# A change to a kernel

A Trainium2 kernel in raw Bass. Each change is traced through the code before it is run; then its result is given, and at the end why.

## The inputs

From the reference program:

~~~python
D_MODEL = 1024
BATCH = 1
SEQ = 512
DEPTH = 2
N_A_LAYERS = DEPTH // 2
N_B_LAYERS = DEPTH - N_A_LAYERS
FOX_HEADS = 16
FOX_HEAD_DIM = D_MODEL // FOX_HEADS
FOX_WIDTH = FOX_HEADS * FOX_HEAD_DIM
FOX_IN_COLS = 3 * FOX_WIDTH + FOX_HEADS
MLA_HEADS = 8
QK_NOPE_DIM = 128
QK_ROPE_DIM = 64
V_HEAD_DIM = 128
Q_LORA_RANK = 384
KV_LORA_RANK = 256
ROPE_BASE = 10000.0
D_FF = 4 * D_MODEL
Q_BLOCK = 128
EPS = 1e-6
DEPTH_2 = 1
N_BRANCH = 4
MIX = D_MODEL // 4
ML_HEADS = 4
ML_DH = MIX // ML_HEADS
ML_CHUNK = 64
GLA_HEADS = 4
GLA_DH = MIX // GLA_HEADS
GLA_RANK = 16
GLA_TAU = 16.0
GLA_CHUNK = 16
CONF_WIDTH = 31
SC_WIDTH = 3
FFN_WIDTH = 3
FFN_HIDDEN = ((8 * D_MODEL // 3 + 255) // 256) * 256
IN_WIDTH = sum(w for _, w in IN_SPLITS)
_drawn_inputs = setup_inputs
def setup_inputs(seed=0):
    out = dict(first_inputs(seed))
    for name, value in second_inputs(seed + 1).items():
        if name != "x":
            out[name + "_2"] = value
    return out
def setup_inputs(seed=0):
    import zlib
    import numpy as np
    out = dict(_drawn_inputs(seed))
    spreads = {}
    factors = {'norm_mix_g': 3.139,
     'kv_norm_g': 8.0,
     'mla_kv_a_norm_g': 7.94,
     'mla_q_a_norm_g': 8.0,
     'tm_post_g_2': 3.706,
     'cm_pre_g_2': 2.943,
     'cm_post_g_2': 4.022,
     'ml_i_bias_2': 64.0,
     'ml_f_bias_2': 51.592,
     'ml_norm_g_2': 8.0,
     'gla_a_bias_2': 6.506,
     'gla_norm_g_2': 8.0,
     'conf_dw_b_2': 8.0,
     'conf_ln_g_2': 8.0,
     'conf_ln_b_2': 44.5,
     'conf_out_b_2': 30.17,
     'merge_gate_b_2': 8.0}
    for name, (base, spread) in spreads.items():
        noise = np.random.default_rng([zlib.crc32(name.encode()), seed]).standard_normal(out[name].shape)
        drawn = base * np.exp(spread * noise) if base else spread * noise
        out[name] = __import__('jax').numpy.asarray(drawn.astype(out[name].dtype))
    for name, factor in factors.items():
        out[name] = (out[name] * factor).astype(out[name].dtype)
    return out
~~~

## The kernel

This version passes the check below. Parts that the changes do not touch are left out, as marked.

~~~python
from contextlib import ExitStack
import numpy as np
import concourse.bass as bass
from concourse import mybir
F32 = mybir.dt.float32
F32R = mybir.dt.float32r
BF16 = mybir.dt.bfloat16
I32 = mybir.dt.int32
ACT = mybir.ActivationFunctionType
ALU = mybir.AluOpType
AX_X = mybir.AxisListType.X
P = 128
T = 512
D = 1024
KT = D // P
PANEL = KT * P
QB = T // P
# ... lines 18 to 29 left out
QKT = Q_RANK // P
# ... lines 31 to 37 left out
DH = MIX // HEADS
# ... lines 39 to 45 left out
HID = ((8 * D // 3 + 255) // 256) * 256
# ... lines 47 to 55 left out
RUNS = (
    ("qkv", 3 * FOX_PAIRS), ("fox_out", KT), ("ff_a", 2 * FF_CHUNKS * KT), ("low", QKT + KVKT + 1),
    ("mla", 2 * MLA_HEADS), ("mla_out", KT), ("ff_b", 2 * FF_CHUNKS * KT), ("mix_in", N_MIX_IN),
    ("merge", (BRANCHES + 1) * KT), ("w_o", KT), ("ffn2", 2 * HID_T + 3 * KT),
)
PANEL0, at = {}, 0
for _name, _n in RUNS:
# ... lines 63 to 69 stand in the diff
LAST = 4
HALVES = [slice(h * T // 2, (h + 1) * T // 2) for h in range(2)]
FF_ORDER = (("u", 0), ("u", 1), ("d", 0), ("u", 2), ("d", 1), ("u", 3), ("d", 2), ("d", 3))
FFN2_ORDER = (("u", 0), ("u", 1), ("d", 0), ("u", 2), ("d", 1), ("d", 2))
VEC_COLS = (
# ... lines 75 to 79 left out
    ("fox_bf", 1), ("ml_bi", 1), ("ml_bf", 1), ("eps", 1), ("eps2", 1), ("one", 1),
)
VEC, at = {}, 0
# ... lines 83 to 86 left out
def panels(w):
    k, n = w.shape
    return w.reshape(k // P, P, n // P, P).transpose(2, 1, 0, 3).reshape(-1)
def one_panel(w):
    k, n = w.shape
    return w.reshape(k // P, P, n).transpose(1, 0, 2).reshape(-1)
def lay_out(i):
# ... lines 94 to 102 left out
    def ffn(layer):
        up, down = f["ffn_w_up"][layer], f["ffn_w_down"][layer]
# ... lines 105 to 110 left out
    s.append(panels(np.concatenate([w, swapped], axis=1)))
# ... lines 112 to 122 left out
    at = 8 * MIX + 2 * HEADS
# ... lines 124 to 130 left out
    for half in range(2):
        s.append(one_panel(narrow[half * D // 2:(half + 1) * D // 2]))
    gla = np.concatenate([gla[:, 3 * MIX:], gla[:, :3 * MIX]], axis=1)
    for part in (conf, sc, ml, gla):
        s.append(panels(part))
    def gate_panels(j):
        for b in range(BRANCHES):
            s.append(one_panel(gate[:, b * D + j * P:b * D + (j + 1) * P]))
    gate_panels(0)
    for j in range(KT):
        cols = slice(j * P, (j + 1) * P)
        if j + 1 < KT:
            gate_panels(j + 1)
        branch = [f[n][0][:, cols] for n in ("w_ml_out_2", "w_gla_out_2", "w_conf_out_2", "w_sc_out_2")]
# ... lines 145 to 155 stand in the diff
                s.append(panels(up[:, j * P:(j + 1) * P]))
                s.append(panels(up[:, HID + j * P:HID + (j + 1) * P]))
        else:
            s.append(panels(down[first[c] * P:first[c + 1] * P]))
    out["wstream"] = np.concatenate(s)
    out["wsmall"] = one_panel(w_f).reshape(P, -1)
    out["ada"] = np.ascontiguousarray(f["ada_w_2"][0].T)
    out["gla_a2"] = np.ascontiguousarray(f["gla_w_a2_2"][0])
    out["cvec"] = np.ascontiguousarray(f["c_2"])
    out["xT"] = np.ascontiguousarray(f["x"][0].T.reshape(KT, P, T).transpose(1, 0, 2)).reshape(P, KT * T)
    v = np.zeros((P, N_VEC), np.float32)
    def put(name, x):
        x = np.asarray(x).reshape(-1)
# ... lines 169 to 205 left out
class Steps:
    def __init__(self, sem):
        self.sem, self.count, self.moved = sem, 0, 0
    def mark(self, ins):
        ins.then_inc(self.sem, 1)
        self.count += 1
        return self.moved + self.count
# ... lines 213 to 219 left out
def program(nc, d, out, crow):
    with ExitStack() as ctx:
        def sb(name, shape, dt=F32):
            return ctx.enter_context(nc.sbuf_tensor(name, shape, dt))
        def sem(name):
            return ctx.enter_context(nc.semaphore(name))
        x = sb("x", [P, KT, T])
        b_hi = [sb(f"b_hi{i}", [P, KT, T], F32R) for i in range(3)]
        with nc.sbuf_tensor("early", [P, KT, T], F32) as early:
# ... lines 229 to 235 left out
        ident = sb("ident", [P, P])
        mask_q = sb("mask_q", [P, P])
        ident_b, mask_b = sb("ident_b", [P, P], BF16), sb("mask_b", [P, P], BF16)
        mean_sq = sb("mean_sq", [P, P])
        small = sb("small", [P, 64])
# ... lines 241 to 243 left out
        bank = [ctx.enter_context(nc.psum_tensor(f"bank{i}", [P, T], F32)) for i in range(8)]
        acc = bank[0:2]
        s_bank = bank[2:5]
        t_bank = bank[5:7]
        c_bank = bank[7]
        def ar(i, n=1):
            return arena[:, i:i + n, :].rearrange("p a t -> p (a t)")
        def col(name, k=0):
            return vec[:, VEC[name] + k:VEC[name] + k + 1]
        rstd, ssum = ar(0), ar(2)
        sq = [ar(3), ar(4)]
        eps = col("eps")
# ... lines 256 to 324 left out
        early_gate = [early[:, i, :] for i in range(EARLY)]
# ... lines 326 to 332 left out
        def gate_at(j, m, b):
            return early_gate[BRANCHES * j + b] if isinstance(j, int) and j < 2 else gate[m][b]
# ... lines 335 to 343 stand in the diff
        up_bank = acc + s_bank[0:2]
        last_bank = acc + s_bank[0:2]
# ... lines 346 to 349 left out
        rmin, rsum, rinv = small[:, 0:8], small[:, 8:16], small[:, 16:24]
        P_AT = [P * i * (i + 1) // 2 for i in range(QB)]
        FOX_PARTS = (((3, 0),), ((2, 0), (0, 3 * P)), ((1, 0),))
        TURNS = ((0,), (1, 3), (2,))
        T_AT = [0, P * QB, 2 * P * QB, P * (2 * QB - 1)]
# ... lines 355 to 362 left out
        prep_hi, prep_lo = sem("prep_hi"), sem("prep_lo")
        norm_sum, norm_rstd, root_ln = sem("norm_sum"), sem("norm_rstd"), sem("root_ln")
# ... lines 365 to 380 left out
        u_out, u_sum, xu_sum, mix_mean = (sem(n) for n in ("u_out", "u_sum", "xu_sum", "mix_mean"))
        x_sq, x_sum, res_sq, res_sum, gain_step = (sem(n) for n in ("x_sq", "x_sum", "res_sq", "res_sum", "gain_step"))
# ... lines 383 to 397 left out
        gw_set, gs_ready, gs_read, kd_turned, kd_read = (
            sem(n) for n in ("gw_set", "gs_ready", "gs_read", "kd_turned", "kd_read"))
# ... lines 400 to 405 stand in the diff
        N_CONST2 = 6
        TILES = {name: n for name, n in RUNS}
        TILES["mla"], TILES["merge"] = 4 * MLA_HEADS, 2 * BRANCHES * KT
        TILE0, before = {}, 0
        for name, _ in RUNS:
            TILE0[name] = before
            before += TILES[name]
        FREE0 = dict(TILE0, w_o=TILE0["mix_in"], ffn2=TILE0["mix_in"] + KT)
# ... lines 414 to 416 left out
        PREP0 = {"fox": 0, "ff_a": KT, "mla": 2 * KT, "cq": 3 * KT, "ckv": 3 * KT + QKT,
# ... lines 418 to 421 left out
        NORM = {"fox": 0, "ff_a": 1, "mla": 2, "cq": 3, "ckv": 4, "ff_b": 5, "x2": 6,
# ... lines 423 to 425 left out
        FFN2_STEPS, first = [], 0
# ... lines 427 to 436 left out
        def _(sp):
# ... lines 438 to 449 left out
            sp.dma_start(ident[:], d["ident"]).then_inc(const_in, 16)
# ... lines 451 to 495 left out
        def _(pool):
            pool.memset(fz[1], 1.0).then_inc(ones_set, 1)
            pool.memset(mean_sq[:], 1.0 / D).then_inc(ones_set, 1)
# ... lines 499 to 516 left out
            pool.wait_ge(hid_lo, HID0["ffn2"])
# ... lines 518 to 525 left out
                pool.memset(conf_pad[:, i * CONF_PAD:i * CONF_PAD + CONF_W - 1], 0.0).then_inc(pads_set, 1)
                pool.memset(sc_pad[:, i * SC_PAD:i * SC_PAD + SC_W - 1], 0.0).then_inc(pads_set, 1)
# ... lines 528 to 533 stand in the diff
                for k in range(n):
                    if before_k is not None:
# ... lines 536 to 542 left out
            def panel_ready(g):
                pe.wait_ge(w_lo_done, g + 1)
# ... lines 545 to 547 left out
            def tile(g, t, slot, buf, n=KT, before_k=None, free=None):
                panel_ready(g)
                bank_free(t if free is None else free)
                products(acc[slot][:], slot, n, lambda k: b_hi[buf][:, k, :],
                         lambda k: b_lo[buf][:, k, :], 0, P, before_k=before_k).then_inc(mm_done, 1)
            def begin(run, p, buf, k0, k1):
# ... lines 554 to 556 left out
                for k in range(k0, k1):
# ... lines 558 to 562 left out
                    last = nc.tensor.matmul(dst, wlo, b_hi[buf][:, k, :], start=False, stop=(k == KT - 1),
                                            skip_group_check=True)
                if k1 == KT:
                    last.then_inc(mm_done, 1)
            def segment(run, first, n, buf, lead=None, before_k=None, depth=KT, begun=False):
                g0, t0, f0 = PANEL0[run] + first, TILE0[run] + first, FREE0[run] + first
# ... lines 569 to 578 left out
            def ready_k(base):
                return lambda k: pe.wait_ge(prep_lo, base + k + 1)
            def sum_squares(norm, prepared, squares=ssum):
                pe.wait_ge(prep_lo, prepared)
                if norm == "fox":
                    pe.wait_ge(ones_set, 2)
                else:
                    pe.wait_ge(norm_rstd, NORM[norm])
                    pe.wait_ge(ctx_lo, CTX0["mla"] + (MLA_HEADS if NORM[norm] >= NORM["ff_b"] else 0))
                nc.tensor.matmul(c_bank[:], mean_sq[:], squares, start=True, stop=True).then_inc(norm_sum, 1)
            def logits(n, m):
                for u, rows in enumerate(((3,), (2,), (1, 0))):
                    if not (isinstance(n, int) and n == 0):
                        pe.wait_ge(p_exp, 3 * n + (u - 2))
                    for qb in rows:
# ... lines 594 to 597 left out
                        nc.tensor.matmul(dst, qa[m][0][:, q], ka[m][0][:, 0:w], start=(qb != 0), stop=False,
                                         skip_group_check=True)
                        nc.tensor.matmul(dst, qa[m][1][:, q], k_rope[:, 0:w], start=False, stop=False,
                                         skip_group_check=True)
# ... lines 602 to 637 left out
            def forget_gates():
                pe.wait_ge(const_in, 16 * N_CONST)
                pe.wait_ge(ws_lo_done, 1)
                for k in range(KT):
                    hi, lo = ws_hi[:, k * FOX_HEADS:(k + 1) * FOX_HEADS], ws_lo[:, k * FOX_HEADS:(k + 1) * FOX_HEADS]
                    dst = s_bank[0][0:FOX_HEADS, :]
                    nc.tensor.matmul(dst, hi, b_hi[0][:, k, :], start=(k == 0), stop=False)
                    nc.tensor.matmul(dst, hi, b_lo[0][:, k, :], start=False, stop=False)
                    last = nc.tensor.matmul(dst, lo, b_hi[0][:, k, :], start=False, stop=(k == KT - 1))
                last.then_inc(f_mm, 1)
# ... lines 648 to 662 left out
            def pair_context(a, vm, c_end):
                pe.wait_ge(t_free, c_end)
                for kb in range(QB):
                    w = T - P * kb
                    for h in range(2):
                        rows = slice(FOX_DH * h, FOX_DH * (h + 1))
                        last = nc.tensor.matmul(c_bank[rows, P * kb:T],
                                                v_tok[vm][:, P * kb + FOX_DH * h:P * kb + FOX_DH * (h + 1)],
                                                probs_t[h][:, T_AT[kb]:T_AT[kb] + w], start=(kb == 0), stop=(kb == QB - 1),
                                                skip_group_check=True)
# ... lines 673 to 757 left out
            g0, t0 = PANEL0["low"], TILE0["low"]
# ... lines 759 to 826 left out
            for f in range(KT):
# ... lines 828 to 834 left out
                last = nc.tensor.matmul(s_bank[2][:], narrow_hi[half][:, n], b_lo[0][:, f, :], start=False, stop=(f == KT - 1),
                                        skip_group_check=True)
                if f % (KT // 2) == KT // 2 - 1:
                    last.then_inc(mm_done, 1)
                last = nc.tensor.matmul(acc[0][:], early_hi[0][:, w], b_lo[0][:, f, :], start=False, stop=(f == KT - 1),
                                        skip_group_check=True)
# ... lines 841 to 902 left out
            def floors(c):
                pe.wait_ge(den_abs, c + 1)
                pe.wait_ge(row_em, 1)
                for m in range(2):
                    rows = slice(DH * m, DH * (m + 1))
                    at = P * (2 * c + m)
                    last = nc.tensor.matmul(head_bank[1 - m][rows, :], sel[:, at:at + DH], row_b, start=True, stop=True,
                                            skip_group_check=True)
# ... lines 911 to 947 left out
            g0, t0 = PANEL0["merge"], TILE0["merge"]
# ... lines 949 to 1059 left out
                merge_tile(2 * jj, 0)
                merge_tile(2 * jj + 1, 1)
# ... lines 1062 to 1076 stand in the diff
                    nc.tensor.matmul(up_bank[p][:], early_hi[p][:, w], b_hi[0][:, f, :], start=(f == 0), stop=False,
                                     skip_group_check=True)
                    nc.tensor.matmul(up_bank[p][:], early_lo[p][:, w], b_hi[0][:, f, :], start=False, stop=False,
                                     skip_group_check=True)
                def third(p, f):
                    ins = nc.tensor.matmul(up_bank[p][:], early_hi[p][:, f * P:(f + 1) * P], b_lo[0][:, f, :], start=False,
                                           stop=(f == KT - 1), skip_group_check=True)
                    if f == KT - 1:
                        ins.then_inc(mm_done, 1)
# ... lines 1086 to 1097 left out
                for s in range(2):
                    panel_ready(g0 + EARLY_W + s)
                    pe.wait_ge(acc_free, f0 + s + 1)
                    products(acc[s][:], s, KT, lambda k: b_hi[0][:, k, :], lambda k: b_lo[0][:, k, :], 0, P).then_inc(mm_done, 1)
                with pe.Fori(EARLY_W // 2 + 1, FFN2_CHUNKS[0]) as half:
                    for s in range(2):
                        tile(2 * half + (g0 + s), 2 * half + (TILE0["ffn2"] + s), s, 0, free=2 * half + (f0 + s))
# ... lines 1105 to 1113 left out
            def last_tile(p, h, lead=None):
# ... lines 1115 to 1122 left out
                for k in range(n):
# ... lines 1124 to 1129 left out
                    ins = nc.tensor.matmul(dst, last_lo[p][:, w], hi, start=False, stop=(k == n - 1))
                ins.then_inc(mm_done, 1)
            def last_sum(h):
                at = HALVES[h]
                pe.wait_ge(half_sum, (LAST - 1) * (h + 1))
                if h == 0:
                    pe.wait_ge(norm_rstd, NORM["ffn_y"])
                nc.tensor.matmul(c_bank[:, at], mean_sq[:], ssum[:, at], start=True, stop=False)
                pe.wait_ge(half_sq, LAST * (h + 1))
                nc.tensor.matmul(c_bank[:, at], mean_sq[:], sq[(LAST - 1) % 2][:, at], start=False, stop=True)\
                    .then_inc(norm_sum, 1)
# ... lines 1141 to 1146 left out
        def _(act):
            def split(half, slot, width, used, to=None):
                act.wait_ge(w_in[slot], 16 * half + 16)
                if used is not None:
                    act.wait_ge(mm_done, used)
                to = w_hi[slot][:, 0:width] if to is None else to
                nc.scalar.activation(to, w_raw[slot][:, 0:width], ACT.Copy).then_inc(w_hi_done, 1)
# ... lines 1154 to 1183 left out
            def prepare(np, src, tile_free, k, s, gain, dst, width=D):
# ... lines 1185 to 1188 left out
                for buf, at, g in zip(dst[0], dst[1], gain):
                    g_col = vec[:, bass.ds(k + VEC[g], 1)]
                    act.activation(b_hi[buf][:, bass.ds(k + at, 1), :].rearrange("p a t -> p (a t)"), src, ACT.Copy,
                                   scale=g_col)
# ... lines 1193 to 1198 left out
            def inverse_root(dst, mean, bias, done):
                act.wait_ge(root_ln, roots.mark(act.activation(dst, mean, ACT.Ln, bias=bias)))
                act.activation(dst, dst, ACT.Exp, scale=-0.5).then_inc(done, 1)
            def root(norm, dst=rstd, bias=eps):
                act.wait_ge(norm_sum, NORM[norm] + 1)
                inverse_root(dst, c_bank[:], bias, norm_rstd)
# ... lines 1205 to 1210 left out
            for k in range(KT):
                if k % (KT // X_PARTS) == 0:
                    act.wait_ge(x_in[k // (KT // X_PARTS)], 16)
                act.activation(b_hi[0][:, k, :], x[:, k, :], ACT.Copy, scale=col("mix_g0", k)).then_inc(prep_hi, 1)
                if k == 0:
                    act.wait_ge(w_first, 16)
                    act.activation(w_hi[0][:, 0:PANEL // 2], w_raw[0][:, 0:PANEL // 2], ACT.Copy).then_inc(first_hi, 1)
                if k == 1:
                    act.wait_ge(w_in[0], 16)
                    act.activation(w_hi[0][:, PANEL // 2:PANEL], w_raw[0][:, PANEL // 2:PANEL], ACT.Copy).then_inc(w_hi_done, 1)
            act.wait_ge(vec_in, 16)
            act.wait_ge(const_in, 16 * N_CONST)
            act.activation(ws_hi, ws_raw, ACT.Copy).then_inc(ws_hi_done, 1)
            for k in range(KT):
                if k >= 2:
                    act.wait_ge(start_sum, k - 1)
                act.activation(sq[k % 2], x[:, k, :], ACT.Square).then_inc(start_sq, 1)
# ... lines 1228 to 1241 left out
            def read_probs(n, m, c, par):
                if not (isinstance(n, int) and n < 2):
                    act.wait_ge(pv_done, n - 1)
                for u, (at, w) in enumerate(((0, T), (T, T), (2 * T, T // 2))):
                    act.wait_ge(t_ready, c + (u + 1))
                    act.activation(probs_t[m][:, at:at + w], t_bank[(par + u) % 2][:, 0:w], ACT.Copy).then_inc(t_free, 1)
            def read_values(m, c, par):
                act.wait_ge(t_ready, c + 1)
                act.activation(v_tok[m], t_bank[par][:], ACT.Copy).then_inc(t_free, 1)
# ... lines 1251 to 1262 left out
            def read_pair(a, units, c, bank):
                for i, (h, u) in enumerate(units):
# ... lines 1265 to 1268 left out
                    act.activation(probs_t[h][:, at:at + w], t_bank[(bank + i) % 2][:, 0:w], ACT.Copy).then_inc(t_free, 1)
            def fox_step(pp, m, attend=True, late=True):
# ... lines 1271 to 1273 left out
                def split_next(i):
                    split(3 * pp + (3 * m + i) // 2, (m + i) % 2, PANEL,
                          3 * p + (i - 1))
# ... lines 1277 to 1287 stand in the diff
                    read_values(o, c + 2 if late else 0, o if late else 0)
                    pair_exponentials(p - 1, o, 0)
                    split_next(2)
                if late:
                    read_pair(p - 2, ((1, 1), (1, 2)), c + 3, m)
                if attend:
# ... lines 1294 to 1296 left out
                if attend:
                    split_next(3)
# ... lines 1299 to 1322 left out
            def ffn(run, hid, before, norm, last_mid):
                for i, (what, c) in enumerate(FF_ORDER):
                    t0 = TILE0[run] + i * KT
                    def square(j, s, t0=t0, c=c):
# ... lines 1327 to 1332 left out
                        act.activation(b_hi[hid[c % 2]][:, bass.ds(j, 1), :].rearrange("p a t -> p (a t)"), ff_s[s],
                                       ACT.Copy).then_inc(sq_hi, 1)
# ... lines 1335 to 1341 left out
            def start(norm):
                root(norm)
                if norm == "ff_b":
# ... lines 1345 to 1347 left out
                    act.activation(final_w[:], final_w[:], ACT.Ln, bias=eps).then_inc(gain_step, 1)
                    act.wait_ge(gain_step, 2)
                    act.activation(final_w[:], final_w[:], ACT.Exp, scale=0.5).then_inc(gain_step, 1)
# ... lines 1351 to 1507 left out
            def denominators(c):
# ... lines 1509 to 1513 left out
                for m in range(2):
                    own_rows, sums = slice(DH * m, DH * (m + 1)), slice(DH * (1 - m), DH * (2 - m))
# ... lines 1516 to 1571 left out
            def keys_read(c):
                act.wait_ge(kd_turned, c + 1)
                act.activation(gla_b[c], s_bank[2][:], ACT.Copy).then_inc(kd_read, 1)
# ... lines 1575 to 1586 left out
            def gate_kept(n):
                act.wait_ge(mm_done, t0 + n + 1)
                j, b = n // BRANCHES, n % BRANCHES
                act.activation(early_gate[n], s_bank[n % 2][:], ACT.Identity, bias=col("gate_b", b * KT + j)).then_inc(gate_early, 1)
# ... lines 1591 to 1625 left out
            def gate_of(j, m, b):
                early = isinstance(j, int) and j < 2
                bank = s_bank[(BRANCHES * j + b) % 2] if early else gate_bank[b]
                act.wait_ge(mm_done, 8 * j + (t0 + b - 3))
                if not early:
# ... lines 1631 to 1633 left out
            def merged_high(j, m):
                act.wait_ge(merge_out, j + 1)
# ... lines 1636 to 1642 stand in the diff
                act.wait_ge(x_done, KT)
                act.activation(sq_x[m], x_tile(k), ACT.Square).then_inc(res_sq, 1)
            def merge_tile(j, jj, m):
                for p, used in enumerate((-8, -4, -3, -2, -1)):
                    i = 5 * m + p - 1
                    split(5 * jj + (half0 + i // 2), i % 2, PANEL, 8 * j + (t0 + used))
# ... lines 1649 to 1662 left out
            w_o_split(0, TILE0["w_o"] - BRANCHES)
            merged_high(KT - 2, 0)
            ready_root()
            def mixed(j):
                s, gain = j % 2, mod[:, 2 * KT + j:2 * KT + j + 1]
                act.wait_ge(prep_lo, j + (PREP0["mix_y"] - 1))
                act.wait_ge(mm_done, j + (TILE0["w_o"] + 1))
                act.activation(sq[s], acc[s][:], ACT.Square).then_inc(prep_hi, 1)
                act.activation(ar(y_at + j), acc[s][:], ACT.Copy, scale=gain).then_inc(u_out, 1)
                if j >= 2:
# ... lines 1673 to 1679 stand in the diff
            merged_high(KT - 1, 1)
            for k in range(KT - 2, KT):
                x_squares(k, k % 2)
# ... lines 1683 to 1708 stand in the diff
                    act.preload_act_table_set("silu_and_others")
            lead0 = lead1 = nothing
            for what, c, first in FFN2_STEPS:
                n, f0 = FFN2_CHUNKS[c], FREE0["ffn2"] + first
                hid_buf, hid0 = b_hi[1 + c % 2], HID0["ffn2"] + HID_AT[c]
                half0, t0 = (PANEL0["ffn2"] + first) // 2, TILE0["ffn2"] + first
                if what == "u":
                    def tap(j, is_v, t0=t0, hid_j=hid0 - HID0["ffn2"], last=2 * HID_T, bank=acc):
                        act.wait_ge(mm_done, 2 * j + (t0 + is_v + 1))
                        w_at = VEC["ffn_w"] + 2 * last + is_v * HID_T + hid_j
                        if not (isinstance(j, int) and j == 0 and hid_j == 0):
                            act.wait_ge(hid_lo if is_v else hid_out, j + (hid_j + (HID0["ffn2"] if is_v else 0)))
                        act.activation(hid_v if is_v else hid_a, bank[is_v][:], ACT.Copy,
                                       scale=vec[:, bass.ds(j + w_at, 1)]).then_inc(tap_last, 1)
# ... lines 1723 to 1770 left out
            def last_squares(p, h):
# ... lines 1772 to 1775 left out
                elif h == 0:
                    act.wait_ge(prep_lo, PREP0["ffn_y"] + KT - LAST - 1 + p)
# ... lines 1778 to 1796 left out
        def _(dve):
            steps = Steps(dve_step)
            def own(ins):
                dve.wait_ge(dve_step, steps.mark(ins))
            def split(half, slot, width=PANEL, early=None):
                dve.wait_ge(w_hi_done, 2 * half + (slot + 1))
                lo, hi = (w_lo[slot][:, 0:width], w_hi[slot][:, 0:width]) if early is None else early
                dve.tensor_tensor(lo, w_raw[slot][:, 0:width], hi.bitcast(F32), ALU.subtract).then_inc(w_lo_done, 1)
# ... lines 1805 to 1854 left out
            def root_set(norm):
                dve.wait_ge(norm_rstd, NORM[norm] + 1)
# ... lines 1857 to 1882 left out
            dve.tensor_tensor(ws_lo, ws_raw, ws_hi.bitcast(F32), ALU.subtract).then_inc(ws_lo_done, 1)
            for k in range(KT):
# ... lines 1885 to 1887 left out
                dve.tensor_tensor(ssum, ssum, sq[k % 2], ALU.add).then_inc(start_sum, 1)
# ... lines 1889 to 1911 left out
            def forget_gates():
                dve.wait_ge(f_mm, 1)
                z, s, a = fz[2], fz[3], fz[0]
                own(dve.tensor_tensor(s, s_bank[0][0:FOX_HEADS, :], rstd[0:FOX_HEADS, :], ALU.mult))
                own(dve.tensor_scalar(z, s, col("fox_bf")[0:FOX_HEADS, :], None, ALU.add))
                dve.scalar_tensor_tensor(s, z, -1.0, z, ALU.mult, ALU.max).then_inc(f_abs, 1)
            def sum_forget_gates():
                z, s, a = fz[2], fz[3], fz[0]
                dve.wait_ge(f_ln, 2)
                dve.wait_ge(ones_set, 2)
                own(dve.scalar_tensor_tensor(a, z, 0.0, s, ALU.min, ALU.subtract))
                dve.tensor_tensor_scan(z, fz[1], a, 0.0, ALU.mult, ALU.add).then_inc(f_cum, 1)
            def pair_rows(dst, t, slot, scale):
                dve.wait_ge(mm_done, t + 1)
                dve.scalar_tensor_tensor(dst, acc[slot][:], scale, rstd, ALU.mult, ALU.mult).then_inc(acc_free, 1)
            def pair_minima(a, m, part):
                for h in range(2):
# ... lines 1929 to 1931 left out
                    for qb, at in FOX_PARTS[part]:
                        w, c = P * (qb + 1), 4 * h + qb
                        last = dve.tensor_tensor_reduce(out=pair_probs[m][h][:, P_AT[qb]:P_AT[qb] + w], in0=src[:, at:at + w],
                                                        in1=c_row[m][h][:, 0:w], scale=1.0, scalar=3.0e38, op0=ALU.add,
                                                        op1=ALU.min, accum_out=rmin[:, c:c + 1])
                    last.then_inc(row_min, 1)
            def pair_normalise(a, m, h):
                dve.wait_ge(p_exp, 6 * a + (h + 5))
                own(dve.reciprocal(rinv[:, 4 * h:4 * h + 4], rsum[:, 4 * h:4 * h + 4]))
                for qb in range(QB):
# ... lines 1942 to 1944 left out
            def fox_step(pp, m, attend=True, late=True):
                p = 2 * pp + m
                if attend:
# ... lines 1948 to 1958 stand in the diff
                    dve.wait_ge(crow_in[1 - m], 32 * pp + 32 * m)
# ... lines 1960 to 1962 left out
                if attend:
# ... lines 1964 to 1967 left out
                if attend:
# ... lines 1969 to 1971 left out
                dve.wait_ge(mm_done, 3 * p + 3)
# ... lines 1973 to 1980 stand in the diff
                steps.enter(pp - 1, 4)
                fox_step(pp, 0)
                fox_step(pp, 1)
            steps.leave(FOX_PAIRS // 2 - 1)
# ... lines 1985 to 2007 left out
            def ffn(run, hid, evac, post, norm, last_post, beside):
                for i, (what, c) in enumerate(FF_ORDER):
                    t0 = TILE0[run] + i * KT
                    def relu(j, s, t0=t0, c=c):
# ... lines 2012 to 2015 left out
                        dve.scalar_tensor_tensor(ff_t[s], acc[s][:], 0.0, rstd, ALU.max, ALU.mult).then_inc(acc_free, 1)
                    def low(j, s, c=c):
                        n = j + (HID0[run] + c * KT)
                        dve.wait_ge(sq_hi, n + 1)
                        dve.tensor_tensor(b_tile(b_lo[hid[c % 2]], j), ff_s[s],
                                          b_tile(b_hi[hid[c % 2]], j).bitcast(F32), ALU.subtract).then_inc(hid_lo, 1)
# ... lines 2022 to 2166 left out
            def normed(n0, k, scale, row):
                if n0 + k >= 4:
                    dve.wait_ge(h_lo, n0 + k - 3)
                dve.scalar_tensor_tensor(mod_t[k % 4], x[:, k, :], mod[:, scale * KT + k:scale * KT + k + 1], row, ALU.mult, ALU.mult)\
                   .then_inc(h_tmp, 1)
# ... lines 2172 to 2205 left out
            def short(i):
# ... lines 2207 to 2211 left out
                for tap in range(1, SC_W):
                    ins = dve.scalar_tensor_tensor(sc_u[i], sc_pad[:, at + tap:at + tap + T], col("sc_w", 2 * tap + i),
# ... lines 2214 to 2304 left out
            def panels(first, last):
                for i in range(first, last):
                    split(half0 + i // 2, i % 2)
                    if i in beside:
                        beside[i]()
# ... lines 2310 to 2379 left out
            def branches(j, m):
                for b in range(BRANCHES):
# ... lines 2382 to 2385 left out
                    if b == 2:
                        bias = vec[:, bass.ds(j + VEC["conf_out_b"], 1)]
                        ins = dve.scalar_tensor_tensor(g, branch_bank[b][:], bias, g, ALU.add, ALU.mult)
                    else:
                        ins = dve.tensor_tensor(g, branch_bank[b][:], g, ALU.mult)
                    ins.then_inc(branch_read, 1)
# ... lines 2392 to 2400 left out
                dve.tensor_tensor(merged[m], merged[m], gate_at(j, m, 3), ALU.add).then_inc(merge_out, 1)
            def merged_low(j, m):
                dve.wait_ge(merge_hi, j + 1)
                dve.tensor_tensor(b_tile(b_lo[2], j), merged[m], b_tile(b_hi[2], j).bitcast(F32), ALU.subtract)\
                   .then_inc(merge_lo, 1)
            def x_sums(k, m):
                dve.wait_ge(res_sq, k + 1)
                if isinstance(k, int) and k == 0:
                    dve.tensor_copy(ssum_x, sq_x[m]).then_inc(res_sum, 1)
                else:
                    dve.wait_ge(res_sum, k)
                    dve.tensor_tensor(ssum_x, ssum_x, sq_x[m], ALU.add).then_inc(res_sum, 1)
# ... lines 2413 to 2424 left out
            with dve.Fori(2, KT // 2) as jj:
                steps.enter(jj - 2, 4)
                merge_tile(2 * jj, jj, 0)
                merge_tile(2 * jj + 1, jj, 1)
# ... lines 2429 to 2435 stand in the diff
            def keep(t0):
                def evac(j, s):
                    dve.wait_ge(mm_done, j + (t0 + 1))
                    dve.tensor_copy(y_tile(j), acc[s][:]).then_inc(acc_free, 1)
                return evac
            def mixed_sums(j):
                s = j % 2
# ... lines 2443 to 2450 stand in the diff
                product = steps.mark(dve.tensor_tensor(x_u, x[:, j, :], ar(y_at + j), ALU.mult))
                dve.wait_ge(acc_free, j + (FREE0["w_o"] + 1))
                into(ssum_u, sq_u[s]).then_inc(u_sum, 1)
# ... lines 2454 to 2460 stand in the diff
            merged_low(KT - 1, 1)
            for k in range(KT - 2, KT):
                x_sums(k, k % 2)
# ... lines 2464 to 2480 stand in the diff
            split(up0 + 2, 0)
# ... lines 2482 to 2505 stand in the diff
                    to_add[k + 2] = added(k + 2)
# ... lines 2507 to 2511 left out
            for what, c, first in FFN2_STEPS:
                n, f0 = FFN2_CHUNKS[c], FREE0["ffn2"] + first
                half0, t0 = (PANEL0["ffn2"] + first) // 2, TILE0["ffn2"] + first
                if what == "u":
                    def taps(j, is_v, f0=f0, hid_j=HID_AT[c], bank=acc):
                        dst = hid_v if is_v else hid_a
                        dve.wait_ge(tap_last, 2 * j + (2 * hid_j + is_v + 1))
                        for tap in (1, 0):
                            back = FFN_W - 1 - tap
                            w = vec[:, bass.ds(j + (VEC["ffn_w"] + tap * 2 * HID_T + is_v * HID_T + hid_j), 1)]
                            ins = dve.scalar_tensor_tensor(dst[:, back:T], bank[is_v][:, 0:T - back], w, dst[:, back:T],
# ... lines 2523 to 2525 left out
                        ins.then_inc(acc_free, 1)
# ... lines 2527 to 2566 left out
                else:
                    def add_to_y(j, s, t0=t0):
                        dve.wait_ge(mm_done, j + (t0 + 1))
                        dve.tensor_tensor(y_tile(j), acc[s][:], y_tile(j), ALU.add).then_inc(acc_free, 1)
# ... lines 2571 to 2647 left out
~~~

## The check

Each version is built for the chip and then run in the instruction-level simulator with its race detector on. The run must end, and the outputs must be finite and agree with the reference within bounds. A version can fail by a data race, a semaphore race, a deadlock, NaN or inf, wrong values, a read of memory that it has not written, or a refusal by the build. The simulator fills memory that was never written with NaN and refuses most reads of bytes that still belong to an earlier tile.

## Change 1, to the kernel above

~~~diff
--- before.py
+++ after.py
@@ -63,7 +63,9 @@
     PANEL0[_name] = at
     at += _n
 N_PANELS = at
-W_O_AT, EARLY_AT = (0, 1, 2, 3, 6, 7, 10, 11), (4, 5, 8, 9)
+EARLY_W = 4
+PANEL0["ffn2"] -= EARLY_W
+N_PANELS -= EARLY_W
 Q_COLS = QKT * (NOPE + 2 * ROPE)
 KV_COLS = KVKT * (NOPE + VDIM)
 FFN2_CHUNKS = (8, 8, HID_T - 16)
@@ -145,11 +147,11 @@
         s.append(one_panel(np.concatenate(branch, axis=0)))
     up, down = f["ffn_w_up_2"][0], f["ffn_w_down_2"][0]
     first = np.cumsum((0,) + FFN2_CHUNKS)
-    begun = len(EARLY_AT) // 2
-    mixed = {at: f["w_o_2"][0][:, j * P:(j + 1) * P] for j, at in enumerate(W_O_AT)}
-    mixed.update({at: up[:, (p % 2) * HID + p // 2 * P:(p % 2) * HID + (p // 2 + 1) * P] for p, at in enumerate(EARLY_AT)})
-    for at in range(len(mixed)):
-        s.append(panels(mixed[at]))
+    s.append(panels(f["w_o_2"][0]))
+    begun = EARLY_W // 2
+    out["wearly"] = np.concatenate(
+        [one_panel(up[:, (p % 2) * HID + p // 2 * P:(p % 2) * HID + (p // 2 + 1) * P]).reshape(P, PANEL) for p in range(EARLY_W)],
+        axis=1)
     for what, c in FFN2_ORDER:
         if what == "u":
             for j in range(first[c] if c else begun, first[c + 1]):
@@ -335,9 +337,11 @@
         y_at = 16
         sq_u, sq_x, x_u = [ar(24), ar(25)], [ar(26), ar(27)], ar(7)
         ssum_u, ssum_xu, ssum_x = ar(28), ar(29), ar(30)
-        cm_mean, rstd_cm = ar(1), ar(31)
-        mean_bank = t_bank + [s_bank[2]]
-        EARLY_W = 4
+        mean_yy, mean_uu, mean_xu, mean_xx = (b[:, 0:QB] for b in (c_bank, acc[1], acc[0], t_bank[0]))
+        tok_s, tok_m, tok_cm = (small[:, QB * i:QB * (i + 1)] for i in range(3))
+        ones, diag = ar(5)[:, 0:P], [ar(12), ar(13)]
+        row_s, row_cm = t_bank[1], s_bank[2]
+        early_raw = [ar(8 + 2 * p, 2) for p in range(EARLY_W)]
         early_hi, early_lo = ([b[1][:, 2 * p:2 * p + 2, :].rearrange("p a t -> p (a t)") for p in range(EARLY_W)]
                               for b in (b_hi, b_lo))
         narrow_hi, narrow_lo = ([e[1][:, h * PANEL // 2:(h + 1) * PANEL // 2] for h in range(2)] for e in (early_hi, early_lo))
@@ -400,6 +404,8 @@
         gu_ready, gu_read, g_state, g_out = (sem(n) for n in ("gu_ready", "gu_read", "g_state", "g_out"))
         gate_early, gate_done, branch_read, merge_out, merge_hi, merge_lo = (
             sem(n) for n in ("gate_early", "gate_done", "branch_read", "merge_out", "merge_hi", "merge_lo"))
+        early_in, early_hi_done, early_lo_done = sem("early_in"), sem("early_hi_done"), sem("early_lo_done")
+        ones_done, diag_done, row_done = sem("ones_done"), sem("diag_done"), sem("row_done")
         y_half, half_sq, half_sum = sem("y_half"), sem("half_sq"), sem("half_sum")
         tap_last, hid_silu, hid_out, hid_hi = (sem(n) for n in ("tap_last", "hid_silu", "hid_out", "hid_hi"))
         N_CONST = 3
@@ -528,6 +534,11 @@
             pool.wait_ge(head_h, 2)
             for w in gla_w:
                 pool.memset(w, 0.0).then_inc(gw_set, 1)
+            for p in range(EARLY_W):
+                pool.wait_ge(merge_out, KT - 1 + p // 2)
+                pool.dma_start(early_raw[p], d["wearly"][:, p * PANEL:(p + 1) * PANEL]).then_inc(early_in, 16)
+            pool.wait_ge(merge_lo, KT - 1)
+            pool.memset(ones, 1.0).then_inc(ones_done, 1)
         @block.tensor
         def _(pe):
             def products(dst, slot, n, rhs_hi, rhs_lo, at, step, width=P, before_k=None):
@@ -1062,15 +1073,30 @@
             branch_tiles(KT - 1, 1)
             pe.wait_ge(branch_read, BRANCHES * (KT - 1) + 1)
             for j in range(KT):
-                tile(PANEL0["w_o"] + W_O_AT[j], TILE0["w_o"] + j, j % 2, 2,
+                tile(PANEL0["w_o"] + j, TILE0["w_o"] + j, j % 2, 2,
                      before_k=(lambda k: pe.wait_ge(merge_lo, k + 1)) if j == 0 else None, free=FREE0["w_o"] + j)
-            sum_squares("mix_y", PREP0["mix_y"] + KT)
-            for i, (sums, src) in enumerate(((u_sum, ssum_u), (xu_sum, ssum_xu), (res_sum, ssum_x))):
+            def token_means(dst, src, first=True, more=False):
+                for b in range(QB):
+                    ins = nc.tensor.matmul(dst[:, b:b + 1], src[:, b * P:(b + 1) * P], mean_sq[:, 0:1],
+                                           start=first and b == 0, stop=not more, skip_group_check=True)
+                return ins
+            pe.wait_ge(prep_lo, PREP0["mix_y"] + KT - 1)
+            token_means(mean_yy, ssum, more=True)
+            pe.wait_ge(prep_hi, PREP0["mix_y"] + KT)
+            token_means(mean_yy, sq[(KT - 1) % 2], first=False).then_inc(norm_sum, 1)
+            for sums, dst, src in ((u_sum, mean_uu, ssum_u), (xu_sum, mean_xu, ssum_xu), (res_sum, mean_xx, ssum_x)):
                 pe.wait_ge(sums, KT)
-                nc.tensor.matmul(mean_bank[i][:], mean_sq[:], src, start=True, stop=True).then_inc(mix_mean, 1)
+                token_means(dst, src).then_inc(mix_mean, 1)
+            pe.wait_ge(ones_done, 1)
+            for i, row in enumerate((row_s, row_cm)):
+                for b in range(QB):
+                    pe.wait_ge(diag_done, QB * i + b + 1)
+                    ins = nc.tensor.matmul(row[:, b * P:(b + 1) * P], ones, diag[i][:, b * P:(b + 1) * P], start=(b == 0),
+                                           stop=True, skip_group_check=True)
+                ins.then_inc(row_done, 1)
             def first_hidden():
                 g0, f0 = PANEL0["ffn2"], FREE0["ffn2"]
-                panel_ready(g0 + EARLY_W - 1)
+                pe.wait_ge(early_lo_done, EARLY_W)
                 bank_free(f0 + 1)
                 def two(p, f):
                     w = slice(f * P, (f + 1) * P)
@@ -1277,11 +1303,11 @@
                 if attend:
                     split_next(1)
                 else:
-                    split_next(3)
                     act.wait_ge(f_abs, 1)
                     act.activation(fz[0], fz[3], ACT.Exp, scale=-1.0).then_inc(f_ln, 1)
                     act.wait_ge(f_ln, 1)
                     act.activation(fz[3], fz[0], ACT.Ln, bias=col("one")[0:FOX_HEADS, :]).then_inc(f_ln, 1)
+                    split_next(3)
                 if late:
                     read_pair(p - 2, ((0, 2), (1, 0)), c, o)
                 if attend:
@@ -1636,7 +1662,7 @@
                 act.activation(b_hi[2][:, bass.ds(j, 1), :].rearrange("p a t -> p (a t)"), merged[m], ACT.Copy)\
                    .then_inc(merge_hi, 1)
             def w_o_split(j, used):
-                split((PANEL0["w_o"] + W_O_AT[j]) // 2, j % 2, PANEL, used)
+                split((PANEL0["w_o"] + j) // 2, j % 2, PANEL, used)
             def x_squares(k, m):
                 if not (isinstance(k, int) and k < 2):
                     act.wait_ge(res_sum, k - 1)
@@ -1673,7 +1699,11 @@
                     act.wait_ge(u_sum, j - 1)
                 act.activation(sq_u[s], acc[s][:], ACT.Square, scale=gain).then_inc(acc_free, 1)
             def early_split(p):
-                split((PANEL0["w_o"] + EARLY_AT[p]) // 2, p % 2, PANEL, None, early_hi[p])
+                act.wait_ge(early_in, 16 * EARLY_W)
+                act.activation(early_hi[p], early_raw[p], ACT.Copy).then_inc(early_hi_done, 1)
+            def to_diagonal(i, tok):
+                for b in range(QB):
+                    act.activation(diag[i][:, b * P:(b + 1) * P], ident[:], ACT.Copy, scale=tok[:, b:b + 1]).then_inc(diag_done, 1)
             t0 = TILE0["w_o"]
             up0 = PANEL0["ffn2"] // 2
             w_o_split(1, t0)
@@ -1683,26 +1713,32 @@
             w_o_split(2, t0 + 1)
             mixed(0)
             w_o_split(3, t0 + 2)
+            mixed(1)
             early_split(0)
-            mixed(1)
-            early_split(1)
             w_o_split(4, t0 + 3)
             mixed(2)
+            early_split(1)
             w_o_split(5, t0 + 4)
+            mixed(3)
             early_split(2)
-            mixed(3)
-            early_split(3)
             w_o_split(6, t0 + 5)
             mixed(4)
+            early_split(3)
             w_o_split(7, t0 + 6)
             mixed(5)
             mixed(6)
             split(up0 + 2, 0, PANEL, t0 + 7)
             mixed(7)
-            root("mix_y")
+            act.wait_ge(early_lo_done, EARLY_W)
+            act.wait_ge(norm_sum, NORM["mix_y"] + 1)
+            inverse_root(tok_s, mean_yy, eps, norm_rstd)
+            act.wait_ge(norm_rstd, NORM["mix_y"] + 1)
+            to_diagonal(0, tok_s)
             split(up0 + 2, 1, PANEL, t0 + 8)
             act.wait_ge(norm_sum, NORM["cm"] + 1)
-            inverse_root(rstd_cm, cm_mean, eps, norm_rstd)
+            inverse_root(tok_cm, tok_m, eps, norm_rstd)
+            act.wait_ge(norm_rstd, NORM["cm"] + 1)
+            to_diagonal(1, tok_cm)
             for k in range(KT):
                 shifted(KT, k, 3)
                 if k == 2:
@@ -1948,11 +1984,12 @@
                     split(3 * pp + (3 * m + 1) // 2, 1 - m)
                 else:
                     root_set("fox")
+                    forget_gates()
                 pair_rows(fq[m], 3 * p, m, -FOX_SCALE)
                 if not attend:
                     clear()
+                    sum_forget_gates()
                     split(3 * pp + (3 * m + 3) // 2, 1 - m)
-                    forget_gates()
                 if late:
                     dve.wait_ge(t_ready, 7 * p - 13)
                 if attend:
@@ -1973,8 +2010,6 @@
                 if attend:
                     dve.wait_ge(t_ready, 7 * p - 8 if late else 1)
                 dve.tensor_tensor(v_t, acc[m][:], rstd, ALU.mult).then_inc(acc_free, 1)
-                if not attend:
-                    sum_forget_gates()
             fox_step(0, 0, attend=False, late=False)
             fox_step(0, 1, late=False)
             with dve.Fori(1, FOX_PAIRS // 2) as pp:
@@ -2429,7 +2464,7 @@
             steps.leave(KT // 2 - 2)
             split(half0 + (5 * KT - 1) // 2, 1)
             def w_o_split(j):
-                split((PANEL0["w_o"] + W_O_AT[j]) // 2, j % 2)
+                split((PANEL0["w_o"] + j) // 2, j % 2)
             branches(KT - 2, 0)
             w_o_split(0)
             merged_low(KT - 2, 0)
@@ -2443,8 +2478,9 @@
                 def into(sums, src):
                     return dve.tensor_tensor(sums, sums, src, ALU.add) if j else dve.tensor_copy(sums, src)
                 dve.wait_ge(prep_hi, j + (PREP0["mix_y"] + 1))
-                dve.wait_ge(prep_lo, j + PREP0["mix_y"])
-                into(ssum, sq[s]).then_inc(prep_lo, 1)
+                if j < KT - 1:
+                    dve.wait_ge(prep_lo, j + PREP0["mix_y"])
+                    into(ssum, sq[s]).then_inc(prep_lo, 1)
                 dve.wait_ge(u_out, j + 1)
                 if j:
                     dve.wait_ge(xu_sum, j)
@@ -2454,7 +2490,8 @@
                 dve.wait_ge(dve_step, product)
                 into(ssum_xu, x_u).then_inc(xu_sum, 1)
             def early_split(p):
-                split((PANEL0["w_o"] + EARLY_AT[p]) // 2, p % 2, early=(early_lo[p], early_hi[p]))
+                dve.wait_ge(early_hi_done, p + 1)
+                dve.tensor_tensor(early_lo[p], early_raw[p], early_hi[p].bitcast(F32), ALU.subtract).then_inc(early_lo_done, 1)
             up0 = PANEL0["ffn2"] // 2
             branches(KT - 1, 1)
             w_o_split(1)
@@ -2464,17 +2501,17 @@
             w_o_split(2)
             mixed_sums(0)
             w_o_split(3)
+            mixed_sums(1)
             early_split(0)
-            mixed_sums(1)
-            early_split(1)
             w_o_split(4)
             mixed_sums(2)
+            early_split(1)
             w_o_split(5)
+            mixed_sums(3)
             early_split(2)
-            mixed_sums(3)
-            early_split(3)
             w_o_split(6)
             mixed_sums(4)
+            early_split(3)
             w_o_split(7)
             mixed_sums(5)
             mixed_sums(6)
@@ -2482,24 +2519,26 @@
             mixed_sums(7)
             root_set("mix_y")
             dve.wait_ge(mix_mean, 1)
-            own(dve.tensor_tensor(cm_mean, mean_bank[0][:], rstd, ALU.mult))
+            dve.tensor_tensor(tok_m, mean_uu, tok_s, ALU.mult).then_inc(prep_lo, 1)
             dve.wait_ge(mix_mean, 2)
-            own(dve.scalar_tensor_tensor(cm_mean, mean_bank[1][:], 2.0, cm_mean, ALU.mult, ALU.add))
-            own(dve.tensor_tensor(cm_mean, cm_mean, rstd, ALU.mult))
+            dve.wait_ge(prep_lo, PREP0["mix_y"] + KT)
+            own(dve.scalar_tensor_tensor(tok_m, mean_xu, 2.0, tok_m, ALU.mult, ALU.add))
+            own(dve.tensor_tensor(tok_m, tok_m, tok_s, ALU.mult))
             dve.wait_ge(mix_mean, 3)
-            own(dve.tensor_tensor(cm_mean, mean_bank[2][:], cm_mean, ALU.add))
-            dve.tensor_scalar(cm_mean, cm_mean, 0.0, None, ALU.max).then_inc(norm_sum, 1)
+            own(dve.tensor_tensor(tok_m, mean_xx, tok_m, ALU.add))
+            dve.tensor_scalar(tok_m, tok_m, 0.0, None, ALU.max).then_inc(norm_sum, 1)
             def added(k):
-                return steps.mark(dve.tensor_tensor(ar(y_at + k), ar(y_at + k), rstd, ALU.mult))
+                return steps.mark(dve.tensor_tensor(ar(y_at + k), ar(y_at + k), row_s[:], ALU.mult))
             def x_new(k):
                 dve.wait_ge(dve_step, to_add[k])
                 dve.tensor_tensor(x[:, k, :], x[:, k, :], ar(y_at + k), ALU.add).then_inc(x_done, 1)
             def normed_new(k):
                 dve.wait_ge(x_done, KT + k + 1)
-                normed(KT, k, 4, rstd_cm)
+                normed(KT, k, 4, row_cm[:])
+            dve.wait_ge(row_done, 1)
             to_add = {k: added(k) for k in range(2)}
             x_new(0)
-            root_set("cm")
+            dve.wait_ge(row_done, 2)
             for k in range(KT):
                 normed_new(k)
                 if k + 2 < KT:
~~~

### Trace

1. The hunks in order.
- Layout: `PANEL0["ffn2"]` and `N_PANELS` fall by 4, and `wearly` becomes a separate input.
- Names: `mean_*` in c_bank, acc[1], acc[0], t_bank[0]; `tok_*` in small[:, 0:12]; `ones` in ar(5); `diag` in ar(12), ar(13); `row_s` in t_bank[1], `row_cm` in s_bank[2]; `early_raw` in ar(8..15). Six semaphores are added.
- Pool: four DMAs and a memset of `ones`.
- PE: w_o panels straight, token means, row broadcast, early wait.
- ACT: the fox split moves later; early splits leave the panel stream; `to_diagonal` is new.
- DVE: fox gates move earlier; the last `ssum` add goes; the cm statistic becomes [P,4].

2. Panel numbers. HID is 2816, so HID_T is 22. With w_o at base W, ffn2 was W+8 and its first four panels were interleaved within W..W+11. Now ffn2 is W+4, and its first streamed panel is `g0 + EARLY_W` = W+8. The stream appends eight w_o panels and then up panels from `begun` = 2, so panel W+8 is u-tile 2, as `split(up0 + 2, 0)` expects. Slot parity holds because 4 is even.

Slot reuse: `w_o_split(2, t0 + 1)` waits for tile 0, and `split(up0 + 2, 0, PANEL, t0 + 7)` waits for tile 6, the last user of slot 0. Slot 1 waits t0+8, which is tile 7. The early splits no longer count in `w_hi_done` or `w_lo_done`, and the panel numbers dropped by the same four. Counts agree.

3. Early weights. `one_panel` of a [1024,128] block gives (P, 8·128), so row p holds block f at f·P, as `w = slice(f * P, ...)` reads it. `ar(8 + 2 * p, 2)` is 1024 floats, one PANEL. Can the DMA overwrite live bytes? It waits `merge_out` 7 for p=0,1 and 8 for p=2,3; the last `merge_out` add is the last `gate_at(j, m, 3)` read. The definition of `gate` is left out; the waits fit gate[0] in ar(8..11) and gate[1] in ar(12..15), and no printed line contradicts this.

Four DMAs share `early_in`, which could be unsafe for partial waits. The Trainium skill's DMA page warns of intermediate counts. ACT waits 64 every time, the full total, so no partial count is used. DVE then waits `early_hi_done` p+1, and PE waits `early_lo_done` 4, which carries both writers.

4. `ones` in ar(5) waits `merge_lo` 7, so the j=6 tile has been read. If `merged[0]` lies there, it is free; its line is left out. `diag` is `early_raw[2]`: ACT waits `early_lo_done` 4 before `to_diagonal`, so DVE has read those bytes. PE waits `ones_done`.

5. Token means. Each matmul uses `src[:, b*P:(b+1)*P]` as a 128x128 stationary and `mean_sq[:, 0:1]` as moving, both F32, giving column b of [P,4]: the mean of each token. Is one `start` per bank enough? The PSUM page of the Trainium skill says first_mm clears the bits of the whole bank on the written quadrants, and a later write without it overwrites where clear. So b=1,2,3 overwrite. The second pass into `mean_yy` has `first=False`, finds bits set and adds sq[1], the missing j=7 square. It waits `prep_hi` PREP0+8.

The dropped `prep_lo` count is made up: j=0..6 give 7, and the `tok_m` instruction gives the eighth. PE needs only 7 before it, so there is no cycle.

6. Removed `sum_squares` waits. It waited for `norm_rstd`, guarding earlier readers of c_bank. `prep_lo` PREP0+7 follows DVE's `branches(KT-1, 1)` and ACT's squares of mixed(6), which come after the earlier norm reads on those in-order engines. So c_bank is free.

acc[1] and acc[0]: `u_sum` 8 follows DVE's wait for `acc_free` of tile 7, set by ACT's last read. Both banks are free. DVE reads acc[1] while PE may write acc[0] or t_bank[0]; these are different banks. t_bank[0], t_bank[1] and s_bank[2] are written after all branch reads.

7. First hidden tile writes acc again. Could it overtake DVE's reads of the means? PE passes `diag_done` 8 first; those follow `norm_sum` cm, which DVE raises after reading all the means. Ordered. `row_cm` and `row_s` are outside up_bank, which is acc + s_bank[0:2].

8. The statistic: s·(s·uu + 2·xu) + xx, each dependent step under `own` or the `prep_lo` wait. Each DVE instruction has at most one PSUM input. ACT takes Ln, Exp, waits `norm_rstd`, then scales `ident` by `tok[:, b:b+1]`, a [P,1] pointer. ones.T @ diag puts token n's value in column n on all partitions. `added` and `normed` read one PSUM row beside SBUF operands. Of the printed names, `small[:, 0:12]` overlays rmin and rsum, last used in the attention layers.

9. Cycle in the tail? ACT: mixed(1), early_split(0), w_o_split(4); DVE has the same order. ACT mixed(3) needs `u_sum` 2, from DVE mixed_sums(1), ahead of its early_split(0). ACT's `early_lo_done` 4 comes from DVE before mixed_sums(5). PE's row_s needs ACT `to_diagonal(0)`, which needs only `norm_sum` from PE's earlier means. No cycle.

10. Fox reorder. DVE now waits `f_mm` before its `pair_rows(fq...)`, which frees acc slot 0. ACT does the two fz steps before splitting panel 3; DVE does `sum_forget_gates` (needs `f_ln` 2) before its split of panel 3. ACT needs only `f_abs`, which DVE raises first. The question is where PE issues `forget_gates`: after tile 2 it would need `acc_free` 1 and hang. That call is left out. Its printed body waits only `const_in` and `ws_lo_done`, both met early, and s_bank[0] is a separate bank. The `own` counts before the loop keep their total. No printed line makes a cycle.

11. Nothing printed fails. The riskiest accesses are the early DMA into ar(8..15), covered by `pool.wait_ge(merge_out, KT - 1 + p // 2)`, and the reuse of acc for means, closed by `pe.wait_ge(sums, KT)` with DVE's `acc_free` wait. The residual risk is the unseen place of PE's forget gates and of other arena aliases. The forecast is a pass.

Verdict before the run: it passes the check (chance of passing: 77 in 100).

### Result

The version passed the check. It also gave the right result on a Trainium2 chip.

## Why change 1 passed

A near version failed with a data race:

~~~text
PsumBankConflict: PSUM bank conflict (core 0): PE WRITE(bank5) and the earlier Activation READ(bank5) both use PSUM bank 5, partitions 0-31, and nothing orders them: the earlier instruction is Activation instruction #924 and engine PE is only synchronized with Activation instructions through #923.
Prior Instruction I-9069 : ACT Activation wait:S[norm_sum]>=9 out=[dt.float32@small_set:[[64, 128], [1, 4]]] in=[dt.float32@bank5_set:[[512, 128], [1, 4]], dt.float32@vec_set+388:[[391, 128], [1, 1]], 1, 0] func=ActivationFunctionType.Ln  update:S[root_ln]++1
[cut]
~~~

From that version to this one:

~~~diff
--- before.py
+++ after.py
@@ -338,6 +338,5 @@
         sq_u, sq_x, x_u = [ar(24), ar(25)], [ar(26), ar(27)], ar(7)
         ssum_u, ssum_xu, ssum_x = ar(28), ar(29), ar(30)
-        mean_bank = t_bank[0]
-        mean_yy, mean_uu, mean_xu, mean_xx = (mean_bank[:, QB * i:QB * (i + 1)] for i in range(4))
+        mean_yy, mean_uu, mean_xu, mean_xx = (b[:, 0:QB] for b in (c_bank, acc[1], acc[0], t_bank[0]))
         tok_s, tok_m, tok_cm = (small[:, QB * i:QB * (i + 1)] for i in range(3))
         ones, diag = ar(5)[:, 0:P], [ar(12), ar(13)]
@@ -1077,5 +1076,5 @@
                 tile(PANEL0["w_o"] + j, TILE0["w_o"] + j, j % 2, 2,
                      before_k=(lambda k: pe.wait_ge(merge_lo, k + 1)) if j == 0 else None, free=FREE0["w_o"] + j)
-            def token_means(dst, src, first=False, more=False):
+            def token_means(dst, src, first=True, more=False):
                 for b in range(QB):
                     ins = nc.tensor.matmul(dst[:, b:b + 1], src[:, b * P:(b + 1) * P], mean_sq[:, 0:1],
@@ -1083,7 +1082,7 @@
                 return ins
             pe.wait_ge(prep_lo, PREP0["mix_y"] + KT - 1)
-            token_means(mean_yy, ssum, first=True, more=True)
+            token_means(mean_yy, ssum, more=True)
             pe.wait_ge(prep_hi, PREP0["mix_y"] + KT)
-            token_means(mean_yy, sq[(KT - 1) % 2]).then_inc(norm_sum, 1)
+            token_means(mean_yy, sq[(KT - 1) % 2], first=False).then_inc(norm_sum, 1)
             for sums, dst, src in ((u_sum, mean_uu, ssum_u), (xu_sum, mean_xu, ssum_xu), (res_sum, mean_xx, ssum_x)):
                 pe.wait_ge(sums, KT)
~~~

The easiest place to break is the four token means. PE makes them in one run, while ACT reads the first and DVE the others, and PE waits for neither reader between groups.

The line that keeps this right is `mean_yy, mean_uu, mean_xu, mean_xx = (b[:, 0:QB] for b in (c_bank, acc[1], acc[0], t_bank[0]))`: banks 7, 1, 0 and 5. ACT's `inverse_root(tok_s, mean_yy, eps, norm_rstd)` reads bank 7 while PE writes 1, 0 and 5. DVE's reads of `mean_uu` and `mean_xu` likewise meet PE writes elsewhere.

The near version cut all four from `t_bank[0]`, bank 5. Its message shows ACT's Ln, with a four-column output, waiting `norm_sum` >= 9 and reading bank 5 against an unordered PE write. The PE instruction is cut; it is likely the `mean_uu` matmul, which waits only for `u_sum`. Disjoint columns do not help: the PSUM page forbids two engines in one bank and quadrant at once, and the message applies the same rule.

With separate banks, `first=True` now clears each bank's bits, and `first=False` lets the last square add to `mean_yy`. Before PE reuses `acc`, `pe.wait_ge(diag_done, QB * i + b + 1)` reaches 8, which follows the last mean read.

The trace in hindsight. The forecast was right. Steps 6 and 7 decided it: different banks during the means, and `diag_done` 8 before `acc` is reused. Step 6 names only DVE's reads; ACT's read of `mean_yy` against PE's next writes, the pair the near version failed on, is not tested.

Step 9 is false in "needs only `norm_sum` from PE's earlier means": ACT reaches `to_diagonal(0)` also through `act.wait_ge(early_lo_done, EARLY_W)` and, from PE, `mm_done` at `t0 + 7` in `split(up0 + 2, 0, PANEL, t0 + 7)` and at `t0 + 8` in `mixed(7)`. Its finding of no cycle stands.

Steps 3, 4, 6 and 10 leaned on left-out lines: `gate`, `merged`, the branch banks and the place of PE's `forget_gates`. The run settles that the fox reorder does not hang and that the checker found no conflict in those aliases.

To carry over. When small results of several matmul groups are placed in PSUM, check by bank and quadrant, not by column, whether another engine reads one group while PE writes the next with no wait between.
